# Regrouping and moving the adaLN modulation folds, and reordering the final-norm sums and output stores at the kernel's tail

A Trainium2 kernel in raw Bass, reviewed for correctness before it was run.

## The reference

~~~python
import jax
import jax.numpy as jnp
from jax import lax
import numpy as np
D_MODEL = 1024
BATCH = 1
SEQ = 512
DEPTH = 2
RET_HEADS = 4
RET_DK = 128
RET_DV = 256
RET_CHUNK = 128
SWA_Q_HEADS = 16
SWA_KV_HEADS = 2
SWA_HEAD_DIM = 64
WINDOW = 128
SWA_BLOCK = 128
D_FF = 2816
ROPE_THETA = 10000.0
NORM_EPS = 1e-6
MAX_POS_OFFSET = 1024
N_MOD = 9
RET_QK_WIDTH = RET_HEADS * RET_DK
RET_V_WIDTH = RET_HEADS * RET_DV
SWA_Q_WIDTH = SWA_Q_HEADS * SWA_HEAD_DIM
SWA_KV_WIDTH = SWA_KV_HEADS * SWA_HEAD_DIM
IN_SPLITS = (RET_QK_WIDTH, RET_QK_WIDTH, RET_V_WIDTH, RET_V_WIDTH, SWA_Q_WIDTH, SWA_KV_WIDTH, SWA_KV_WIDTH, D_MODEL, D_MODEL)
IN_COLS = sum(IN_SPLITS)
kernel_name = 'hybrid_retention_swa_macaron_adaln'
def rmsnorm(x, gain):
    xf = x.astype(jnp.float32)
    y = xf * lax.rsqrt(jnp.mean(xf * xf, axis=-1, keepdims=True) + NORM_EPS)
    return (y * gain.astype(jnp.float32)).astype(x.dtype)
def modulate(h, shift, scale):
    return h * (1 + scale[:, None, :]) + shift[:, None, :]
def swiglu(h, w_up, w_down):
    gate, up = jnp.split(h @ w_up, 2, axis=-1)
    return (jax.nn.silu(gate) * up) @ w_down
def rope_tables(positions, dim):
    inv_freq = 1.0 / (ROPE_THETA ** (jnp.arange(0, dim, 2, dtype=jnp.float32) / dim))
    ang = positions.astype(jnp.float32)[..., None] * inv_freq
    return jnp.cos(ang), jnp.sin(ang)
def apply_rope(x, cos, sin):
    xf = x.astype(jnp.float32)
    x1, x2 = jnp.split(xf, 2, axis=-1)
    c = cos[:, :, None, :]
    s = sin[:, :, None, :]
    return jnp.concatenate([x1 * c - x2 * s, x2 * c + x1 * s], axis=-1).astype(x.dtype)
def head_groupnorm(y):
    mu = jnp.mean(y, axis=-1, keepdims=True)
    var = jnp.mean(jnp.square(y - mu), axis=-1, keepdims=True)
    return (y - mu) * lax.rsqrt(var + NORM_EPS)
def chunkwise_retention(q, k, v):
    B, T, H, dk = q.shape
    dv = v.shape[-1]
    C = RET_CHUNK
    N = T // C
    f32 = jnp.float32
    log_gamma = jnp.log1p(-(2.0 ** (-5.0 - jnp.arange(H, dtype=f32))))
    qc = (q.astype(f32) * (dk ** -0.5)).reshape(B, N, C, H, dk)
    kc = k.astype(f32).reshape(B, N, C, H, dk)
    vc = v.astype(f32).reshape(B, N, C, H, dv)
    idx = jnp.arange(C, dtype=f32)
    rel = idx[:, None] - idx[None, :]
    decay_intra = jnp.where(rel[None] >= 0,
                            jnp.exp(jnp.maximum(rel, 0.0)[None] * log_gamma[:, None, None]),
                            0.0)
    scores = jnp.einsum('bnihd,bnjhd->bnhij', qc, kc) * decay_intra[None, None]
    intra = jnp.einsum('bnhij,bnjhe->bnihe', scores, vc)
    zeta = jnp.exp((C - 1 - idx)[None, :] * log_gamma[:, None])
    xi = jnp.exp((idx + 1)[None, :] * log_gamma[:, None])
    chunk_kv = jnp.einsum('bnjhd,hj,bnjhe->nbhde', kc, zeta, vc)
    gamma_chunk = jnp.exp(C * log_gamma)[None, :, None, None]
    def step(state, kv_n):
        return state * gamma_chunk + kv_n, state
    _, prev_states = lax.scan(step, jnp.zeros((B, H, dk, dv), f32), chunk_kv)
    cross = jnp.einsum('bnihd,nbhde,hi->bnihe', qc, prev_states, xi)
    return (intra + cross).reshape(B, T, H, dv)
def sliding_window_gqa_sinks(q, k, v, sinks):
    B, T, Hq, d = q.shape
    Hkv = k.shape[2]
    G = Hq // Hkv
    C = SWA_BLOCK
    N = T // C
    qb = q.reshape(B, N, C, Hkv, G, d)
    kb = k.reshape(B, N, C, Hkv, d)
    vb = v.reshape(B, N, C, Hkv, d)
    pad = jnp.zeros_like(kb[:, :1])
    k2 = jnp.concatenate([jnp.concatenate([pad, kb[:, :-1]], axis=1), kb], axis=2)
    v2 = jnp.concatenate([jnp.concatenate([pad, vb[:, :-1]], axis=1), vb], axis=2)
    scores = jnp.einsum('bnikgd,bnjkd->bkgnij', qb, k2).astype(jnp.float32) * (d ** -0.5)
    qi = jnp.arange(C)[:, None] + C
    kj = jnp.arange(2 * C)[None, :]
    rel = qi - kj
    band = (rel >= 0) & (rel < WINDOW)
    blk_valid = (jnp.arange(N)[:, None, None] > 0) | (kj >= C)[None]
    mask = band[None] & blk_valid
    scores = jnp.where(mask, scores, -jnp.inf)
    sink = jnp.broadcast_to(sinks.astype(jnp.float32).reshape(Hkv, G)[None, :, :, None, None, None],
                            scores.shape[:-1] + (1,))
    logits = jnp.concatenate([scores, sink], axis=-1)
    m = jnp.max(logits, axis=-1, keepdims=True)
    p = jnp.exp(logits - m)
    probs = p[..., :-1] / jnp.sum(p, axis=-1, keepdims=True)
    out = jnp.einsum('bkgnij,bnjkd->bnikgd', probs.astype(v.dtype), v2)
    return out.reshape(B, T, Hq * d)
def hybrid_mixer(h, cos_r, sin_r, cos_s, sin_s, w_in, sinks, w_branch_ret, w_branch_swa, w_out):
    B, T, _ = h.shape
    offsets = np.cumsum(IN_SPLITS)[:-1]
    rq, rk, rv, rg, sq, sk, sv, gate_r, gate_s = jnp.split(h @ w_in, offsets, axis=-1)
    rq = apply_rope(rq.reshape(B, T, RET_HEADS, RET_DK), cos_r, sin_r)
    rk = apply_rope(rk.reshape(B, T, RET_HEADS, RET_DK), cos_r, sin_r)
    ret = chunkwise_retention(rq, rk, rv.reshape(B, T, RET_HEADS, RET_DV))
    ret = head_groupnorm(ret).reshape(B, T, RET_V_WIDTH).astype(h.dtype)
    ret = jax.nn.silu(rg) * ret
    branch_ret = ret @ w_branch_ret
    sq = apply_rope(sq.reshape(B, T, SWA_Q_HEADS, SWA_HEAD_DIM), cos_s, sin_s)
    sk = apply_rope(sk.reshape(B, T, SWA_KV_HEADS, SWA_HEAD_DIM), cos_s, sin_s)
    sv = sv.reshape(B, T, SWA_KV_HEADS, SWA_HEAD_DIM)
    branch_swa = sliding_window_gqa_sinks(sq, sk, sv, sinks) @ w_branch_swa
    merged = jax.nn.sigmoid(gate_r) * branch_ret + jax.nn.sigmoid(gate_s) * branch_swa
    return merged @ w_out
def setup_inputs(seed: int = 0) -> dict:
    key = jax.random.key(seed)
    ks = jax.random.split(key, 20)
    f32 = jnp.float32
    def dense(k, shape, fan_in, mult=1.0):
        return jax.random.normal(k, shape, f32) * (mult * fan_in ** -0.5)
    def gains(k, shape):
        return 1.0 + 0.05 * jax.random.normal(k, shape, f32)
    x = jax.random.normal(ks[0], (BATCH, SEQ, D_MODEL), f32)
    c = jax.random.normal(ks[1], (BATCH, D_MODEL), f32)
    offset = jax.random.randint(ks[2], (BATCH, 1), 0, MAX_POS_OFFSET, dtype=jnp.int32)
    positions = (offset + jnp.arange(SEQ, dtype=jnp.int32)[None, :]).astype(jnp.int32)
    return {
        'x': x,
        'c': c,
        'positions': positions,
        'norm_ffn1': gains(ks[3], (DEPTH, D_MODEL)),
        'norm_mix': gains(ks[4], (DEPTH, D_MODEL)),
        'norm_ffn2': gains(ks[5], (DEPTH, D_MODEL)),
        'final_norm': gains(ks[6], (D_MODEL,)),
        'w_ada': dense(ks[7], (DEPTH, D_MODEL, N_MOD * D_MODEL), D_MODEL, 0.5),
        'b_ada': 0.02 * jax.random.normal(ks[8], (DEPTH, N_MOD * D_MODEL), f32),
        'ffn1_w_up': dense(ks[9], (DEPTH, D_MODEL, 2 * D_FF), D_MODEL),
        'ffn1_w_down': dense(ks[10], (DEPTH, D_FF, D_MODEL), D_FF),
        'ffn2_w_up': dense(ks[11], (DEPTH, D_MODEL, 2 * D_FF), D_MODEL),
        'ffn2_w_down': dense(ks[12], (DEPTH, D_FF, D_MODEL), D_FF),
        'w_in': dense(ks[13], (DEPTH, D_MODEL, IN_COLS), D_MODEL),
        'sinks': jax.random.normal(ks[14], (DEPTH, SWA_Q_HEADS), f32),
        'w_branch_ret': dense(ks[15], (DEPTH, RET_V_WIDTH, D_MODEL), RET_V_WIDTH),
        'w_branch_swa': dense(ks[16], (DEPTH, SWA_Q_WIDTH, D_MODEL), SWA_Q_WIDTH),
        'w_out': dense(ks[17], (DEPTH, D_MODEL, D_MODEL), D_MODEL),
    }
def reference(x, c, positions, norm_ffn1, norm_mix, norm_ffn2, final_norm, w_ada, b_ada,
              ffn1_w_up, ffn1_w_down, ffn2_w_up, ffn2_w_down, w_in, sinks,
              w_branch_ret, w_branch_swa, w_out):
    cos_r, sin_r = rope_tables(positions, RET_DK)
    cos_s, sin_s = rope_tables(positions, SWA_HEAD_DIM)
    c_act = jax.nn.silu(c)
    for l in range(DEPTH):
        mod = c_act @ w_ada[l] + b_ada[l]
        sh1, sc1, g1, sh2, sc2, g2, sh3, sc3, g3 = jnp.split(mod, N_MOD, axis=-1)
        h = modulate(rmsnorm(x, norm_ffn1[l]), sh1, sc1)
        x = x + 0.5 * g1[:, None, :] * swiglu(h, ffn1_w_up[l], ffn1_w_down[l])
        h = modulate(rmsnorm(x, norm_mix[l]), sh2, sc2)
        x = x + g2[:, None, :] * hybrid_mixer(h, cos_r, sin_r, cos_s, sin_s, w_in[l], sinks[l],
                                              w_branch_ret[l], w_branch_swa[l], w_out[l])
        h = modulate(rmsnorm(x, norm_ffn2[l]), sh3, sc3)
        x = x + 0.5 * g3[:, None, :] * swiglu(h, ffn2_w_up[l], ffn2_w_down[l])
    return rmsnorm(x, final_norm)
_drawn_inputs = setup_inputs
def setup_inputs(seed=0):
    import zlib
    import numpy as np
    out = dict(_drawn_inputs(seed))
    spreads = {}
    factors = {'norm_ffn1': 5.276, 'norm_mix': 3.673, 'norm_ffn2': 5.129, 'sinks': 38.052}
    for name, (base, spread) in spreads.items():
        noise = np.random.default_rng([zlib.crc32(name.encode()), seed]).standard_normal(out[name].shape)
        drawn = base * np.exp(spread * noise) if base else spread * noise
        out[name] = jnp.asarray(drawn.astype(out[name].dtype))
    for name, factor in factors.items():
        out[name] = (out[name] * factor).astype(out[name].dtype)
    return out
~~~

## The kernel before

This version passed the check below.

Parts that the change does not touch are left out, as marked.

~~~python
import numpy as np
import concourse.bass as bass
from concourse import mybir
from contextlib import ExitStack, contextmanager
D, T, DEPTH, P = 1024, 512, 2, 128
FF = 2816
KT = D // P
TT = T // P
FT = FF // P
HALF = FT // 2
RH, DV = 4, 256
QH, HD = 16, 64
EPS = 1e-6
MOD_TILES = 9 * KT
RQ, RK, RG, SQ, SK, SV, GR, GS = 0, 4, 16, 24, 32, 33, 34, 42
RV_COL = 1024
UP_UNIT, DOWN_UNIT = KT * P, HALF * P
HALF_PAIRS = HALF + KT // 2
FFN_PAIRS = 2 * HALF_PAIRS
V_PAIRS = 4
KV_PAIR = FFN_PAIRS
V0 = KV_PAIR + 1
HEAD0 = V0 + V_PAIRS
GATE_S0 = HEAD0 + 3 * RH
GATE_R0 = GATE_S0 + KT
OUT0 = GATE_R0 + KT
FFN2 = OUT0 + KT // 2
LAYER_PAIRS = FFN2 + FFN_PAIRS
UNGATED = V_PAIRS
LAYER_GATED = LAYER_PAIRS - UNGATED
JOBS, FIRST_JOBS = 36, 8
SCALE_PE, SHIFT_PE, FIRST_BUFS = 6, 4, 9
ACT_COPIES, FIRST_AHEAD = (5, 6, 7), 3
HALF_JOBS = HALF + KT // 2 - 2
GATE_JOBS, MIX_JOBS = HALF - 2, HALF + 4
FOLDS = 4
LAYER_SPLITS = 4 * KT
LAYER_ROPES = 1 + 4 * RH
LAYER_SIDES = 1 + 6 * RH
ADDED = KT - 2
H_IN_A = 2 * KT - HALF
LAYER_SHIFTS = 10
LAYER_USED = 2 + (KT - 1) + 2
LAG, SPREAD_AT = 3, 2
LAYER_STEPS, FIRST_PAIR_STEPS = 142, 13
TWO_PI = 6.283185307179586
RET_BLOCKS = ((0,), (1, 3), (2,))
RET_PARTS = len(RET_BLOCKS)
RET_AT = {0: (0, 0), 1: (1, 0), 3: (1, T - P), 2: (0, 0)}
RET_TO = {0: 0, 1: 1, 3: 1, 2: 2}
C1 = 6.28125
C2 = float(np.float32(TWO_PI - C1).view(np.uint32) & 0xFFFFF000)
C2 = float(np.array(int(C2), np.uint32).view(np.float32))
C3 = float(np.float32(TWO_PI - C1 - C2))
ROUND = 12582912.0
MASKED = -1e30
K_ID, K_COL = 0, P
K_FOLD = K_COL + 8
K_DECAY = K_FOLD + P
K_MASK = K_DECAY + RH * T
K_ALL = K_MASK + 2 * T
# ... lines 62 to 84 left out
def decoder(nc, x, c, positions, norm_ffn1, norm_mix, norm_ffn2, final_norm, w_ada, b_ada,
# ... lines 86 to 88 left out
    ACT, ALU, AX = mybir.ActivationFunctionType, mybir.AluOpType, mybir.AxisListType
    ctx = ExitStack()
    with ctx:
        def sb(name, shape, dtype):
            return ctx.enter_context(nc.sbuf_tensor("sb_" + name, shape, dtype))
        def sem(name):
            return ctx.enter_context(nc.semaphore(name))
        XV = sb("x_or_values", [P, KT, T], F)
# ... lines 97 to 101 left out
        K = sb("consts", [P, K_ALL], F)
        cos_r, sin_r = sb("cos_r", [P, T], F), sb("sin_r", [P, T], F)
        cos_s, sin_s = sb("cos_s", [P, T], F), sb("sin_s", [P, T], F)
        pos_i, pos_f = sb("pos_i", [P, T], I32), sb("pos_f", [P, T], F)
        vcols = sb("vector_cols", [P, 64 + 2 * MOD_TILES], F)
        c_act = sb("c_act", [P, KT], F)
        mod = sb("mod", [P, MOD_TILES], F)
        gain = sb("gain", [P, KT], F)
        half_gate = sb("half_gate", [P, KT], F)
        sink = sb("sinks", [P, DEPTH * QH], F)
        sm = sb("small", [P, 128], F)
        scratch = sb("scratch", [P, 12544], F)
# ... lines 114 to 147 left out
        V = XV[:, :, :].rearrange("p (h e) t -> p h (e t)", h=RH).rearrange("p h (t e) -> p h t e", e=DV)
# ... lines 149 to 157 left out
        pA = [ctx.enter_context(nc.psum_tensor(f"ps_proj{s}", [P, T], F)) for s in range(2)]
        pM = ctx.enter_context(nc.psum_tensor("ps_mid", [P, 4, T], F))
        pO = ctx.enter_context(nc.psum_tensor("ps_o", [P, T], F))
        pS = ctx.enter_context(nc.psum_tensor("ps_small", [P, T], F))
# ... lines 162 to 164 left out
        x_spill = nc.dram_tensor("x_spill", [P, KT * T], F, kind="Internal").ap()
# ... lines 166 to 226 left out
        def gated_no(l, off):
            return l * LAYER_GATED + (off if off < V0 else off - UNGATED)
        def job_no(l, q):
            return l * JOBS + q - FIRST_JOBS
        def fold_no(l, n):
            return FOLDS * l + n
        GATE_FOLD, MIX_FOLD, REST_FOLD, NEXT_FOLD = 0, 1, 2, 3
        NORM_SPLIT = {"ffn1": 0, "mix": KT, "ret": 2 * KT, "ffn2": 3 * KT}
        NORM_NO = {"ffn1": 0, "mix": 1, "ret": 2, "ffn2": 3}
        MOD_COL = {"ffn1": 0, "mix": 3 * KT, "ffn2": 6 * KT}
        GAIN_COL = {"ffn1": 8, "mix": 24, "ffn2": 40, "final": 56}
        FFN = (("ffn1", 0), ("ffn2", FFN2))
        STAGE = {"ffn1": 0, "mix": 1, "ffn2": 2}
        SHIFT_NO = {"ffn1": 0, "mix": 4, "ffn2": 6}
        USED_NO = {"ffn1": 0, "mix": 2, "ffn2": KT + 1}
        SHIFT_FOLD = {"mix": MIX_FOLD, "ffn2": MIX_FOLD}
# ... lines 243 to 275 left out
        def _(sp):
            sp.dma_start(K[:, 0:K_DECAY], consts[:, 0:K_DECAY]).then_inc(const_in, 16)
            sp.dma_start(vec_rows[0:8, 0, :], c.rearrange("b (k p) -> (b k) p", p=P)).then_inc(const_in, 16)
            def load(b, s, src, k=KT, carried=False, shifts=None):
                sp.wait_ge(lo_ready, 2 * b + s + 1)
                if shifts is not None:
                    sp.sem_inc(carrier["sp"], 1)
                    sp.wait_ge(shift_read, shifts + s + 1)
# ... lines 284 to 302 left out
            def tables():
                sp.dma_start(K[:, K_DECAY:], consts[:, K_DECAY:]).then_inc(tables_in, 16)
                sp.dma_start(sink[:, :], sinks.rearrange("l h -> (l h)").unsqueeze(0).broadcast_to([P, DEPTH * QH])).then_inc(tables_in, 16)
            for n in range(2 * KT):
                if n == FIRST_AHEAD:
# ... lines 308 to 318 left out
            tables()
            with sp.Fori(0, DEPTH) as l:
                with sp.If(l > 0):
                    for s in range(2):
                        load(pair_no(l, 0), s, up_v[0][l, s, 0], carried=True)
# ... lines 324 to 340 left out
                    load(b + 2, 1, in_v[l, RG + 1 + 2 * i])
                with sp.Fori(0, KT) as m:
                    load(pair_no(l, GATE_S0) + m, 0, in_v[l, GS + m])
                    load(pair_no(l, GATE_S0) + m, 1, sq_v["swa"][l, m])
                for first, end in ((0, 4), (4, KT)):
                    with sp.Fori(first, end) as m:
                        load(pair_no(l, GATE_R0) + m, 0, in_v[l, GR + m])
                        load(pair_no(l, GATE_R0) + m, 1, sq_v["ret"][l, m])
                    if first == 0:
                        sp.wait_ge(split_lo, LAYER_SPLITS * l + NORM_SPLIT["ffn2"])
                        sp.wait_ge(x_out, 16 * (l + 1))
                        sp.dma_start(XV[:, :, :].rearrange("p k t -> p (k t)"), x_spill).then_inc(x_back, 16)
                with sp.Fori(0, KT // 2) as j:
                    for s in range(2):
                        load(pair_no(l, OUT0) + j, s, sq_v["out"][l, 2 * j + s])
                ffn_loads(l, 1, 0)
                ffn_loads(l, 1, 1)
            for n in range(TT):
                sp.wait_ge(o_first, n + 1)
                sp.wait_ge(o_last, n + 1)
                sp.dma_start(out[0].rearrange("(t p) d -> p t d", p=P)[:, n, :], out_tok[:, n, :]).then_inc(stored, 16)
            sp.wait_ge(stored, 16 * TT)
        @block.gpsimd
        def _(pool):
            st = Steps(pool, pool_step)
            pool.wait_ge(const_in, 16 * 2)
            pool.wait_ge(vec_in, 16 * (5 + DEPTH))
            pool.tensor_copy(pos_f[:, :], pos_i[:, :]).then_inc(pos_done, 1)
            pool.wait_ge(pos_done, 1)
            pool.wait_ge(unit_done, 2 * HALF + 3)
            angle_tmp = pos_i[:, :].bitcast(F)
            angles(pool, st, 0, cos_r[:, :], sin_r[:, :], angle_tmp).then_inc(ang_done_r, 1)
            pool.wait_ge(ang_done_r, 1)
            angles(pool, st, 2, cos_s[:, :], sin_s[:, :], angle_tmp).then_inc(ang_done_s, 1)
            def add_squares(no, k):
                pool.wait_ge(sq_ready, KT * no + k + 1)
                if k > 1:
                    pool.wait_ge(sq_used, ADDED * no + k - 1)
                pool.sem_inc(carrier["pool"], 1)
                pool.tensor_tensor(square_sum, square_sum, squares[:, k % 2, :], ALU.add).then_inc(sq_used, 1)
            def shift_products(l, name, b, p, ready, value, between=lambda: None):
                pool.wait_ge(ready, value)
# ... lines 383 to 386 left out
                for s in range(2):
                    if s:
                        between()
                    no, acc = shift_no(l, name) + 2 * p + s, shift_acc[2 * p + s]
                    if not isinstance(no, int) or no > 0:
                        pool.wait_ge(shift_made, no)
                    pool.wait_ge(landed[s], 16 * (b + p + 1))
# ... lines 394 to 403 left out
                    pool.tensor_tensor(acc, shift_tmp[:, 0:P], shift_tmp[:, P:2 * P], ALU.add).then_inc(shift_made, 1)
            with st.loop(0, DEPTH, LAYER_SHIFTS * 2) as l:
                for k in range(1, ADDED):
                    add_squares(3 * l + 1, k)
                shift_products(l, "mix", pair_no(l, KV_PAIR), 0, mod_done, fold_no(l, MIX_FOLD) + 2,
                               lambda: add_squares(3 * l + 1, ADDED))
                pool.wait_ge(ss_ready, 3 * l + 2)
                pool.sem_inc(carrier["pool"], 1)
                pool.memset(k_all[:, :, 0:P], 0.0).then_inc(k_zero, 1)
# ... lines 413 to 451 left out
        def _(act):
# ... lines 453 to 456 left out
            for l in range(DEPTH):
                act.dma_start(vec_rows[0:MOD_TILES, 1 + l, :], b_ada[l].rearrange("(k p) -> k p", p=P)).then_inc(vec_in, 16)
            act.dma_start(pos_i[:, :], positions.broadcast_to([P, T])).then_inc(vec_in, 16)
            act.wait_ge(c_ps, 1)
# ... lines 461 to 465 left out
            def square(no, k, s, ready, value):
                act.wait_ge(ready, value)
                if not isinstance(no, int):
                    act.wait_ge(ss_ready, no)
                if not isinstance(k, int) or k >= 3:
                    act.wait_ge(sq_used, ADDED * no + k - 2)
                to = square_sum if isinstance(k, int) and k == 0 else squares[:, s, :]
                act.activation(to, XV[:, k, :], ACT.Square).then_inc(sq_ready, 1)
            def trig(cos, sin, col, done):
                act.wait_ge(done, 1)
                st.mark(act.activation(cos[:, :], sin[:, :], ACT.Abs))
                st.wait()
# ... lines 478 to 482 left out
            def load_job(l, q):
                for s in range(2):
                    act.wait_ge(ada_used, 2 * job_no(l, q) + s + 1)
                    act.dma_start(ada_raw[s], ada_v[l, q, s]).then_inc(ada_in[s], 16)
            def load_next_layers_job(l, n):
                with act.If(l < DEPTH - 1):
                    next_l = nc.s_assert_within(l + 1, 1, DEPTH - 1, skip_runtime_bounds_check_because="the last layer does not come here")
                    for s in range(2):
                        act.wait_ge(ada_used, 2 * job_no(l, JOBS + n) + s + 1)
                        act.dma_start(ada_raw[s], ada_v[next_l, n, s]).then_inc(ada_in[s], 16)
            def final_scale(k):
# ... lines 494 to 541 left out
            def ffn(l, f):
                name, first = FFN[f]
                for half in range(2):
# ... lines 545 to 574 left out
                    else:
# ... lines 576 to 578 left out
                        up(HALF - 1, DOWN_UNIT, own)
                    def down(j, n_next, load=None):
                        end = half == 1 and isinstance(j, int) and j > 0
                        for s in range(2):
# ... lines 583 to 644 left out
            with act.Fori(0, DEPTH) as l:
# ... lines 646 to 764 left out
                ffn(l, 1)
            act.wait_ge(rstd_ready, 4 * DEPTH + 1)
            for n in range(TT):
                act.wait_ge(y_last, n + 1)
                act.activation(out_tok[:, n, T:2 * T], last_banks[n][:, :], ACT.Copy, scale=rstd[:, n:n + 1]).then_inc(o_last, 1)
        @block.vector
        def _(dve):
# ... lines 772 to 785 left out
            def ada_sum_job(l, q, slot):
# ... lines 787 to 805 left out
                dve.reduce_sum(ada_part[:, bass.ds(8 * slot, 8)], ada_turned.rearrange("p (j r) -> p j r", r=32), AX.X).then_inc(ada_part_done, 1)
            def ada_store(fold, q, n, bias):
                dve.wait_ge(ada_fold, fold + 1)
                for a in range(4):
# ... lines 810 to 912 left out
            def halve_gate(l, name):
                at = MOD_COL[name] + 2 * KT
                dve.wait_ge(mod_done, fold_no(l, {"ffn1": GATE_FOLD, "mix": MIX_FOLD, "ffn2": REST_FOLD}[name]) + 2)
                st.mark(dve.tensor_scalar(half_gate[:, :], mod[:, at:at + KT], 0.5, None, ALU.mult))
                st.wait()
                dve.sem_inc(carrier["dve"], 1)
            def ffn(l, f):
                name, first = FFN[f]
                for half in range(2):
                    b0, g0 = pair_no(l, first + half * HALF_PAIRS), gated_no(l, first + half * HALF_PAIRS)
                    a0 = FT * (2 * l + f) + HALF * half
                    q0 = FIRST_JOBS + HALF_JOBS * half
                    def up(i, n_next, jobs=None, split_first=True):
                        b, g = b0 + i, g0 + i
# ... lines 927 to 937 left out
                    def own_job(n):
                        n = HALF_JOBS * half + n
                        ada_sum_job(l, FIRST_JOBS + n, n)
                    def next_layers_job(n):
                        with dve.If(l < DEPTH - 1):
                            ada_sum_job(l, JOBS + n, n)
                    if half == 0:
                        if f:
                            first_pairs(l, f)
                        else:
                            with dve.If(l > 0):
                                made = st.made
                                first_pairs(l, f)
                                assert st.made - made == FIRST_PAIR_STEPS
                            with dve.If(l < 1):
                                up(0, UP_UNIT)
                                up(1, UP_UNIT)
                                split_weights(b0 + 3, 0, UP_UNIT)
                        job = (lambda n: next_layers_job(n - 3)) if f else (lambda n: own_job(n - 2))
                        up(2, UP_UNIT, (lambda n: ada_sum_job(l, JOBS - 1, JOBS - 1 - FIRST_JOBS)) if f else job, False)
                        with st.loop(3, HALF - 1, 0) as i:
                            up(i, UP_UNIT, job)
                        up(HALF - 1, DOWN_UNIT, job)
                        if f:
                            last = FIRST_JOBS + GATE_JOBS + MIX_JOBS
                            ada_store(fold_no(l, REST_FOLD), last, JOBS - last, MOD_TILES * l + 2 * last)
                        if f == 0:
                            ada_store(fold_no(l, GATE_FOLD), FIRST_JOBS, GATE_JOBS, MOD_TILES * l + 2 * FIRST_JOBS)
                        else:
                            with dve.If(l < DEPTH - 1):
                                ada_store(fold_no(l, NEXT_FOLD), 0, FIRST_JOBS, nc.s_assert_within(
                                    MOD_TILES * (l + 1), MOD_TILES, MOD_TILES * (DEPTH - 1),
                                    skip_runtime_bounds_check_because="the last layer does not come here"))
                        halve_gate(l, name)
                    else:
                        own = None if f else own_job
                        with st.loop(0, HALF - 1, 0) as i:
                            up(i, UP_UNIT, own)
                        up(HALF - 1, DOWN_UNIT, own)
                    mixed = FIRST_JOBS + GATE_JOBS
                    def down(j, n_next):
                        first, end = half == 1 and isinstance(j, int) and j == 0, half == 1 and isinstance(j, int) and j > 0
                        no = 3 * l + (3 if f else 1)
                        for s in range(2):
                            add_gated(s, g0 + HALF + j, b0 + HALF + j, 2 * j + s)
                            if end:
                                in_next_layer(dve, l, f, lambda: split_weights(b0 + HALF + j + 1, s, n_next))
                            else:
                                split_weights(b0 + HALF + j + 1, s, n_next)
                            if first and s == 0:
                                if f == 0:
                                    ada_store(fold_no(l, MIX_FOLD), mixed, MIX_JOBS, MOD_TILES * l + 2 * mixed)
                                    dve.wait_ge(mod_done, fold_no(l, MIX_FOLD) + 2)
                                    gain_of(l, "mix", no)
                                else:
                                    with dve.If(l < DEPTH - 1):
                                        dve.wait_ge(mod_done, fold_no(l, NEXT_FOLD) + 2)
                                        gain_of(next_layer(l), "ffn1", no)
                            if half == 1:
                                in_next_layer(dve, l, f, lambda: scaled_lo(no, 2 * j + s))
                    down(0, DOWN_UNIT)
                    first_own = HALF - 2 + 2 * half
                    if f == 0:
                        own_job(first_own)
                    with st.loop(1, KT // 2 - 1, 0) as j:
                        down(j, DOWN_UNIT)
                        if f == 0:
                            own_job(first_own + j)
                    down(KT // 2 - 1, UP_UNIT)
                    if f == 0 and half == 0:
                        own_job(first_own + KT // 2 - 1)
            def rope(no, side_no, ps, cos, sin, outs, s=None):
                dve.wait_ge(swapped, side_no + 1)
                dve.wait_ge(rope_done, no + 1)
                first = dve.tensor_tensor(work, ps[:, :], cos[:, :], ALU.mult)
                if s is None:
                    st.mark(first)
                else:
                    first.then_inc(bank_free[s], 1)
                st.mark(dve.tensor_tensor(side, side, sin[:, :], ALU.mult))
                st.wait()
                for to, p0, p1 in outs:
                    last = dve.tensor_tensor(to, work[p0:p1], side[p0:p1], ALU.add)
                last.then_inc(rope_done, 1)
            def maxima(no, l, i, t, half, w):
                dve.wait_ge(scores, no + 1)
                mask = K[:, K_MASK + T * half:K_MASK + T * (half + 1)]
                dve.tensor_tensor(probs[w].rearrange("p (a t) -> p a t", a=2), pM[:, 0:2, :],
                                  mask.unsqueeze(1).broadcast_to([P, 2, T]), ALU.add).then_inc(masked, 1)
                dve.wait_ge(masked, no + 1)
# ... lines 1028 to 1049 left out
            def swa_out(no, tile):
                dve.wait_ge(o_hi, no + 1)
                dve.tensor_tensor(Alo[:, KT + tile, :], pO[:, :], Ahi[:, KT + tile, :].bitcast(F), ALU.subtract).then_inc(o_done, 1)
            def first_sum(n, acc, tile, done):
                col = c_act[:, n % KT:n % KT + 1]
                dve.wait_ge(first_in[n], 16)
# ... lines 1056 to 1059 left out
                else:
                    dve.wait_ge(first_step, n)
                    ins = dve.scalar_tensor_tensor(acc, tile, col, acc, ALU.mult, ALU.add)
                ins.then_inc(done if n % KT == KT - 1 else first_step, 1)
                if n == KT - 1:
                    dve.wait_ge(done, 1)
                    dve.sem_inc(first_step, 1)
            def x_normed(k):
# ... lines 1068 to 1072 left out
                dve.tensor_tensor(xn[:, k, :], XV[:, k, :], pO[:, :], ALU.mult).then_inc(xn_done, 1)
            def first_columns(rows, n, at, bank, done, col):
                dve.wait_ge(first_used, done)
                diag = first_diag[:, 0:n * P].rearrange("p (m c) -> p m c", c=P)
                st.mark(dve.tensor_tensor(diag, rows.rearrange("p (m c) -> p m c", c=P), ident.unsqueeze(1).broadcast_to([P, n, P]), ALU.mult))
# ... lines 1078 to 1094 left out
            dve.wait_ge(cols_ps, 1)
            dve.tensor_copy(vcols[:, :], pS[:, 0:64 + 2 * MOD_TILES]).then_inc(cols_done, 1)
            dve.wait_ge(cols_done, 1)
            first_columns(pM[:, 2:4, :].rearrange("p a t -> p (a t)")[:, 0:SCALE_PE * P], SCALE_PE, KT, pA[0], KT, scale_col).then_inc(scale_mod, 1)
# ... lines 1099 to 1124 left out
            with st.loop(0, DEPTH, LAYER_STEPS) as l:
# ... lines 1126 to 1192 left out
                def middle(i):
# ... lines 1194 to 1220 left out
                    split_weights(b + 3, 1, UP_UNIT)
                def decay(i, part):
                    dve.wait_ge(st_ps, RET_PARTS * numbers(i)[3] + part + 1)
                    for n in RET_BLOCKS[part]:
                        w, (bank, at) = T - P * n, RET_AT[n]
# ... lines 1226 to 1300 left out
                ffn(l, 1)
            rstd_of(TT, 1.0 / D, ss_ready, 3 * DEPTH + 1)
            dve.wait_ge(rstd_ready, 4 * DEPTH + 1)
            for n in range(TT):
                dve.wait_ge(y_first, n + 1)
                dve.tensor_scalar(out_tok[:, n, 0:T], pM[:, n, :], rstd[:, n:n + 1], None, ALU.mult).then_inc(o_first, 1)
        @block.tensor
        def _(pe):
# ... lines 1309 to 1320 left out
            for k in range(FIRST_AHEAD):
                first_rows(k, scale_rows)
            pe.wait_ge(x_in, 16)
            for k in range(KT):
                if k >= 2:
                    if k - 2 in ACT_COPIES:
                        pe.wait_ge(xt_act, ACT_COPIES.index(k - 2) + 1)
                    else:
                        pe.wait_ge(xt_done, k - 1)
                for t in range(TT):
                    last = pe.transpose(pA[k % 2][:, P * t:P * (t + 1)], xtok[:, t, P * k:P * (k + 1)], ident)
                last.then_inc(xt_ps, 1)
            pe.wait_ge(vec_in, 16 * (5 + DEPTH))
            pe.transpose(pS[:, 0:64], vec_rows[0:64, 0, :], ident[0:64, 0:64])
            for n in range(DEPTH):
                last = pe.transpose(pS[:, 64 + MOD_TILES * n:64 + MOD_TILES * (n + 1)], vec_rows[0:MOD_TILES, 1 + n, :],
                                    ident[0:MOD_TILES, 0:MOD_TILES])
            last.then_inc(cols_ps, 1)
            def sum_squares(no):
                for part, tile in enumerate((square_sum, squares[:, 1, :])):
                    if part == 0:
                        pe.wait_ge(sq_used, ADDED * (no + 1))
                    else:
                        pe.wait_ge(sq_ready, KT * no + KT)
                    for t in range(TT):
                        last = pe.matmul(pS[:, t:t + 1], tile[:, P * t:P * (t + 1)], ones,
                                         start=(part == t == 0), stop=(part == 1), skip_group_check=True)
                last.then_inc(ss_ready, 1)
            def product(bank, s, k, hi, lo, first, last):
                w = slice(P * k, P * (k + 1))
                pe.matmul(bank, Whi[s][:, w], hi, start=first, stop=False)
                pe.matmul(bank, Whi[s][:, w], lo, start=False, stop=False)
                return pe.matmul(bank, Wlo[s][:, w], hi, start=False, stop=last)
            def h_tile(k):
                return Hhi[:, k, :], Hlo[:, k, :]
            def a_tile(k):
                return Ahi[:, k, :], Alo[:, k, :]
            def start_unit(b, g, s):
                pe.wait_ge(lo_ready, 2 * b + s + 3)
                pe.wait_ge(bank_free[s], g + 1)
            def unit(b, g, s, tiles, at=0, n=KT, waits={}, used=(), after={}, bank=None, freed=None):
                start_unit(b, g if freed is None else freed, s)
                bank = pA[s][:, :] if bank is None else bank
                for k in range(n):
                    if k in waits:
                        pe.wait_ge(*waits[k])
# ... lines 1367 to 1377 left out
            def first_pair(l, name, b, g, used=(), sums_first=False):
                no = stage_no(l, name)
                def spread():
                    spread_rstd(4 * l + NORM_NO[name], pO, 0).then_inc(rb_ready, 1)
                unit(b, g, 0, h_tile, waits={k: (gx_lo, KT * no + k + 1) for k in range(KT)}, after={2: lambda: sum_squares(no)})
                if sums_first:
                    shift_sums(l, name, 0)
                unit(b, g, 1, h_tile, used=used, after={SPREAD_AT: spread})
                if not sums_first:
                    shift_sums(l, name, 0)
            def fold_jobs(fold, end, slot, n):
                pe.wait_ge(ada_part_done, end)
                pe.matmul(pC[:, 0:8 * n], fold_rows, ada_part[:, 8 * slot:8 * (slot + n)], start=True, stop=True).then_inc(ada_fold, 1)
# ... lines 1391 to 1416 left out
            def ffn(l, f):
                name, first = FFN[f]
                for half in range(2):
                    b0, g0 = pair_no(l, first + half * HALF_PAIRS), gated_no(l, first + half * HALF_PAIRS)
                    a0 = FT * (2 * l + f) + HALF * half
                    q0 = FIRST_JOBS + HALF_JOBS * half
                    def tile(k):
                        return normalised(name, k)
# ... lines 1425 to 1445 left out
                    if half == 0:
                        if f:
                            deferred_pairs()
                        else:
                            with pe.If(l > 0):
                                deferred_pairs()
                            with pe.If(l < 1):
                                pair_by_tile()
                                for p in range(1, 3):
                                    for s in range(2):
                                        unit(b0 + p, g0 + p, s, tile)
                    with pe.Fori(0 if half else 3, HALF) as i:
                        for s in range(2):
                            unit(b0 + i, g0 + i, s, tile)
                    def down(j, between=lambda: None):
                        for s in range(2):
                            unit(b0 + HALF + j, g0 + HALF + j, s, a_tile, 0, HALF,
                                 {0: (act_lo, a0 + HALF), HALF - 1: (act_lo, a0 + HALF + 1)})
                            if s == 0:
                                between()
                    def fold_next():
                        with pe.If(l < DEPTH - 1):
                            pe.wait_ge(mod_done, fold_no(l, REST_FOLD) + 2)
                            fold_jobs(fold_no(l, NEXT_FOLD), job_no(l, JOBS + FIRST_JOBS), 0, FIRST_JOBS)
                    mixed, rest = GATE_JOBS, GATE_JOBS + MIX_JOBS
                    if half == 0:
                        if f:
                            fold_jobs(fold_no(l, REST_FOLD), job_no(l, JOBS), rest, JOBS - FIRST_JOBS - rest)
                        down(0, fold_next if f else (lambda: fold_jobs(fold_no(l, GATE_FOLD), job_no(l, FIRST_JOBS + mixed), 0, mixed)))
                        with pe.Fori(1, KT // 2) as j:
                            down(j)
                    elif f == 0:
                        down(0, lambda: fold_jobs(fold_no(l, MIX_FOLD), job_no(l, FIRST_JOBS + rest), mixed, MIX_JOBS))
                        with pe.Fori(1, KT // 2) as j:
                            down(j)
                    else:
                        with pe.Fori(0, KT // 2) as j:
                            down(j)
            def swa_scores(no, t, half):
                for n in range(2):
                    blk = 2 * half + n
                    for a in range(2):
                        p = slice(HD * a, HD * (a + 1))
                        last = pe.matmul(pM[:, a, 256 * n:256 * (n + 1)], sq[p, t, P * blk:P * (blk + 1)],
                                         k_cur[p, P * blk:P * (blk + 2)], start=True, stop=True)
                last.then_inc(scores, 1)
            def swa_transposes(no, w, half):
                pe.wait_ge(p_ready, no + 1)
                for a in range(2):
                    for n in range(0 if half else 1, 4):
# ... lines 1496 to 1500 left out
            def swa_values(no, half):
# ... lines 1502 to 1508 left out
                return last
            with pe.Fori(0, DEPTH) as l:
                ffn(l, 0)
                first_pair(l, "mix", pair_no(l, KV_PAIR), gated_no(l, KV_PAIR), range(KT - 1), True)
                pe.wait_ge(shift_cols, shift_no(l, "mix") // 2 + 1)
                for j in range(2 * V_PAIRS):
# ... lines 1515 to 1521 left out
                    for t in range(TT):
                        if j == 4:
                            pe.wait_ge(v_done, 2 * TT * l + t + 1)
                        for kk in range(2):
                            k = 2 * (j % 4) + kk
                            if j < 4 and t == 0:
                                pe.wait_ge(split_lo, LAYER_SPLITS * l + NORM_SPLIT["mix"] + k + 1)
                            w, tok = slice(T * kk, T * (kk + 1)), slice(P * t, P * (t + 1))
                            pe.matmul(pM[:, t, :], Hhi[:, k, tok], Whi[s][:, w], start=(k == 0), stop=False)
                            pe.matmul(pM[:, t, :], Hhi[:, k, tok], Wlo[s][:, w], start=False, stop=False)
                            last = pe.matmul(pM[:, t, :], Hlo[:, k, tok], Whi[s][:, w], start=False, stop=(k == KT - 1))
                        if j % 4 == 3 and t < TT - 1:
                            last.then_inc(v_ps, 1)
                    last.then_inc(unit_done, 1)
# ... lines 1536 to 1564 left out
                def tail(i, unit_0, unit_1, values_first):
                    b, g, rope0, n0 = numbers(i)
                    h0, o0 = 4 * n0, 2 * n0
                    def ret_scores(part):
                        for n in RET_BLOCKS[part]:
                            w, (bank, at) = T - P * n, RET_AT[n]
                            last = pe.matmul(pM[:, bank, at:at + w], rk[:, P * n:P * (n + 1)], rq[:, P * n:T], start=True, stop=True)
                        last.then_inc(st_ps, 1)
                    def ret_values(part):
                        pe.wait_ge(st_done, RET_PARTS * n0 + part + 1)
                        for n in RET_BLOCKS[part]:
                            w, (bank, at) = T - P * n, RET_AT[n]
                            for e in range(2):
                                last = pe.matmul(pM[:, 2 + e, P * n:T], v_cur[:, n, P * e:P * (e + 1)], ret_s[RET_TO[n]][:, at:at + w],
                                                 start=(part == 0), stop=(part == RET_PARTS - 1))
                        return last
                    probs_read(h0 + 1)
# ... lines 1582 to 1596 left out
                    if values_first:
                        swa_values(h0 + 3, 1).then_inc(o_ps, 1)
                    for part in range(RET_PARTS - 1):
                        ret_values(part)
                    ret_values(RET_PARTS - 1).then_inc(y_ps, 1)
                    if not values_first:
                        swa_values(h0 + 3, 1).then_inc(o_ps, 1)
                def variance(i):
# ... lines 1605 to 1628 left out
                unit(b + 1, g + 1, 1, a_tile, KT)
                with pe.Fori(2, KT) as m:
                    unit(b + m, g + m, 0, h_tile)
                    unit(b + m, g + m, 1, a_tile, KT)
                b, g = pair_no(l, GATE_R0), gated_no(l, GATE_R0)
                with pe.Fori(0, KT) as m:
                    unit(b + m, g + m, 0, h_tile)
                    unit(b + m, g + m, 1, a_tile, 0, KT, {0: (split_lo, LAYER_SPLITS * l + NORM_SPLIT["ffn2"])})
                b, g = pair_no(l, OUT0), gated_no(l, OUT0)
                def out(j):
                    for s in range(2):
                        unit(b + j, g + j, s, a_tile, KT, KT, {0: (mg_lo, KT * (l + 1)), KT - 1: (mg_lo, KT * (l + 1) + 1)})
                with pe.Fori(0, KT // 2) as j:
                    out(j)
                ffn(l, 1)
            def turn(bank, n, k, first):
                return pe.transpose(bank[:, P * (k - first):P * (k - first + 1)], XV[:, k, P * n:P * (n + 1)], ident)
            half = KT // 2
            for k in range(half):
                pe.wait_ge(z_ready, k + 1)
                for n in range(TT):
                    last = turn(pM[:, n, :], n, k, 0)
                    if k == half - 1:
                        last.then_inc(y_first, 1)
            sum_squares(3 * DEPTH)
            for s in range(2):
                pe.wait_ge(bank_free[s], LAYER_GATED * DEPTH + 1)
            for n in range(TT):
                if n == TT - 1:
                    pe.wait_ge(rstd_ready, 4 * DEPTH + 1)
                for k in range(half, KT):
                    pe.wait_ge(z_ready, k + 1)
                    last = turn(last_banks[n], n, k, half)
                last.then_inc(y_last, 1)
_INS = ['x', 'c', 'positions', 'norm_ffn1', 'norm_mix', 'norm_ffn2', 'final_norm', 'w_ada', 'b_ada',
        'ffn1_w_up', 'ffn1_w_down', 'ffn2_w_up', 'ffn2_w_down', 'w_in', 'sinks', 'w_branch_ret',
        'w_branch_swa', 'w_out']
def kernel(**inputs):
    import concourse.bacc as bacc
    from concourse.bass_utils import run_bass_kernel_spmd
    nc = bacc.Bacc("TRN2", target_bir_lowering=False, num_devices=1, dynamic_dma_scratch_size=1024)
    arrays = {f"in_{n}": np.ascontiguousarray(inputs[n]) for n in _INS}
    arrays["in_consts"] = constants()
    args = [nc.dram_tensor(n, a.shape, mybir.dt.from_np(a.dtype), kind="ExternalInput").ap() for n, a in arrays.items()]
    args.append(nc.dram_tensor("out_0", (1, T, D), mybir.dt.float32, kind="ExternalOutput").ap())
# ... lines 1674 to 1677 left out
~~~

## The change

The gate fold now takes 8 jobs and the mix fold 16, so the first FFN's gate no longer waits for the last job of the up phase. The fold for the next layer's first modulation columns moves from the start to the end of the second FFN's first down phase, on both the tensor and the vector engine, so that `halve_gate` and the down phase start earlier. At the tail, the sum of squares is split around the first transposes so that the final reciprocal norm is ready sooner. Each token tile is stored in two halves, so the vector engine's half can leave before the scalar engine's half is written.

~~~diff
--- before.py
+++ after.py
@@ -31,9 +31,9 @@
 JOBS, FIRST_JOBS = 36, 8
 SCALE_PE, SHIFT_PE, FIRST_BUFS = 6, 4, 9
 ACT_COPIES, FIRST_AHEAD = (5, 6, 7), 3
 HALF_JOBS = HALF + KT // 2 - 2
-GATE_JOBS, MIX_JOBS = HALF - 2, HALF + 4
+GATE_JOBS, MIX_JOBS = HALF - 3, HALF + 5
 FOLDS = 4
 LAYER_SPLITS = 4 * KT
 LAYER_ROPES = 1 + 4 * RH
 LAYER_SIDES = 1 + 6 * RH
@@ -355,12 +355,12 @@
                         load(pair_no(l, OUT0) + j, s, sq_v["out"][l, 2 * j + s])
                 ffn_loads(l, 1, 0)
                 ffn_loads(l, 1, 1)
             for n in range(TT):
-                sp.wait_ge(o_first, n + 1)
-                sp.wait_ge(o_last, n + 1)
-                sp.dma_start(out[0].rearrange("(t p) d -> p t d", p=P)[:, n, :], out_tok[:, n, :]).then_inc(stored, 16)
-            sp.wait_ge(stored, 16 * TT)
+                for done, at in ((o_first, 0), (o_last, T)):
+                    sp.wait_ge(done, n + 1)
+                    sp.dma_start(out[0, P * n:P * (n + 1), at:at + T], out_tok[:, n, at:at + T]).then_inc(stored, 16)
+            sp.wait_ge(stored, 16 * 2 * TT)
         @block.gpsimd
         def _(pool):
             st = Steps(pool, pool_step)
             pool.wait_ge(const_in, 16 * 2)
@@ -962,13 +962,8 @@
                             last = FIRST_JOBS + GATE_JOBS + MIX_JOBS
                             ada_store(fold_no(l, REST_FOLD), last, JOBS - last, MOD_TILES * l + 2 * last)
                         if f == 0:
                             ada_store(fold_no(l, GATE_FOLD), FIRST_JOBS, GATE_JOBS, MOD_TILES * l + 2 * FIRST_JOBS)
-                        else:
-                            with dve.If(l < DEPTH - 1):
-                                ada_store(fold_no(l, NEXT_FOLD), 0, FIRST_JOBS, nc.s_assert_within(
-                                    MOD_TILES * (l + 1), MOD_TILES, MOD_TILES * (DEPTH - 1),
-                                    skip_runtime_bounds_check_because="the last layer does not come here"))
                         halve_gate(l, name)
                     else:
                         own = None if f else own_job
                         with st.loop(0, HALF - 1, 0) as i:
@@ -1005,8 +1000,13 @@
                             own_job(first_own + j)
                     down(KT // 2 - 1, UP_UNIT)
                     if f == 0 and half == 0:
                         own_job(first_own + KT // 2 - 1)
+                    if f and half == 0:
+                        with dve.If(l < DEPTH - 1):
+                            ada_store(fold_no(l, NEXT_FOLD), 0, FIRST_JOBS, nc.s_assert_within(
+                                MOD_TILES * (l + 1), MOD_TILES, MOD_TILES * (DEPTH - 1),
+                                skip_runtime_bounds_check_because="the last layer does not come here"))
             def rope(no, side_no, ps, cos, sin, outs, s=None):
                 dve.wait_ge(swapped, side_no + 1)
                 dve.wait_ge(rope_done, no + 1)
                 first = dve.tensor_tensor(work, ps[:, :], cos[:, :], ALU.mult)
@@ -1335,18 +1335,20 @@
             for n in range(DEPTH):
                 last = pe.transpose(pS[:, 64 + MOD_TILES * n:64 + MOD_TILES * (n + 1)], vec_rows[0:MOD_TILES, 1 + n, :],
                                     ident[0:MOD_TILES, 0:MOD_TILES])
             last.then_inc(cols_ps, 1)
-            def sum_squares(no):
-                for part, tile in enumerate((square_sum, squares[:, 1, :])):
+            def sum_squares(no, parts=(0, 1)):
+                for part in parts:
+                    tile = squares[:, 1, :] if part else square_sum
                     if part == 0:
                         pe.wait_ge(sq_used, ADDED * (no + 1))
                     else:
                         pe.wait_ge(sq_ready, KT * no + KT)
                     for t in range(TT):
                         last = pe.matmul(pS[:, t:t + 1], tile[:, P * t:P * (t + 1)], ones,
                                          start=(part == t == 0), stop=(part == 1), skip_group_check=True)
-                last.then_inc(ss_ready, 1)
+                if part:
+                    last.then_inc(ss_ready, 1)
             def product(bank, s, k, hi, lo, first, last):
                 w = slice(P * k, P * (k + 1))
                 pe.matmul(bank, Whi[s][:, w], hi, start=first, stop=False)
                 pe.matmul(bank, Whi[s][:, w], lo, start=False, stop=False)
@@ -1470,11 +1472,13 @@
                     mixed, rest = GATE_JOBS, GATE_JOBS + MIX_JOBS
                     if half == 0:
                         if f:
                             fold_jobs(fold_no(l, REST_FOLD), job_no(l, JOBS), rest, JOBS - FIRST_JOBS - rest)
-                        down(0, fold_next if f else (lambda: fold_jobs(fold_no(l, GATE_FOLD), job_no(l, FIRST_JOBS + mixed), 0, mixed)))
+                        down(0, (lambda: None) if f else (lambda: fold_jobs(fold_no(l, GATE_FOLD), job_no(l, FIRST_JOBS + mixed), 0, mixed)))
                         with pe.Fori(1, KT // 2) as j:
                             down(j)
+                        if f:
+                            fold_next()
                     elif f == 0:
                         down(0, lambda: fold_jobs(fold_no(l, MIX_FOLD), job_no(l, FIRST_JOBS + rest), mixed, MIX_JOBS))
                         with pe.Fori(1, KT // 2) as j:
                             down(j)
@@ -1643,15 +1647,17 @@
                 ffn(l, 1)
             def turn(bank, n, k, first):
                 return pe.transpose(bank[:, P * (k - first):P * (k - first + 1)], XV[:, k, P * n:P * (n + 1)], ident)
             half = KT // 2
+            sum_squares(3 * DEPTH, (0,))
             for k in range(half):
+                if k == half // 2:
+                    sum_squares(3 * DEPTH, (1,))
                 pe.wait_ge(z_ready, k + 1)
                 for n in range(TT):
                     last = turn(pM[:, n, :], n, k, 0)
                     if k == half - 1:
                         last.then_inc(y_first, 1)
-            sum_squares(3 * DEPTH)
             for s in range(2):
                 pe.wait_ge(bank_free[s], LAYER_GATED * DEPTH + 1)
             for n in range(TT):
                 if n == TT - 1:
~~~

## The check

The check is the build for the chip, then a run in the instruction-level simulator with its race detector on. The run must end, and the outputs must be finite and agree with the reference within bounds. The ways it can end:

A. it passes
B. a data race: two accesses to the same memory (SBUF, PSUM or DRAM) that nothing orders, a PSUM bank conflict among them
C. a semaphore race: a wait that different increments can meet, or an increment or clear that is not ordered with a wait and can change what the wait sees
D. deadlock or hang: instructions wait on each other for ever, whether the build finds the cycle, the simulator stops, or the run times out
E. NaN or inf turns up in an output or on the way
F. wrong values: finite, but they differ from the reference by more than the check allows
G. a read of memory that was never written or still holds another tile's data, or an access out of bounds
H. the build refuses the kernel: no space, an operand or instruction that the hardware rules do not allow, or a check of the builder such as low-precision accumulation
I. the chip stops the program with an error

## The review, before the run

**Fold boundaries.**
- Each job makes two `mod` columns. GATE now covers jobs 8–15 (columns 16–31), MIX jobs 16–31 (32–63), and REST jobs 32–35 (64–71). `GATE_JOBS + MIX_JOBS` stays 24.
- `halve_gate` for ffn1 needs 16–23, which GATE covers. The mix scale (32–39) is read by `gain_of(l, "mix", no)` only after `mod_done` reaches MIX+2. The ffn2 gate (64–71) is still in REST.
- Columns 32 and 33 now arrive with MIX instead of GATE. No shown reader takes them between the two folds.

**Job counts.**
- PE waits `ada_part_done >= job_no(l, 16)`, which is 36l+8. DVE runs own jobs 0–8 in `up(2)`..`up(10)`, so the value is reached.
- MIX waits 36l+24: 9 + 4 + 11 jobs precede it.
- Layer 0 adds 28 + 8 = 36, so layer 1's base holds.

**New overlap at GATE.** PE may now read `ada_part` slots 0–7 while DVE writes slot 8 in the last up step. Columns 0:64 and 64:72 are disjoint. REST already allowed the same pattern (slots 24–27 read while low slots are written).

**Width of `pC`.** MIX now writes `pC[:, 0:128]`, where it was 120. The definition of `pC` is not shown. A view of exactly 120 columns would refuse the build or touch a neighbour. A 512-column bank leaves room, but no visible line closes this.

**NEXT fold on PE.**
- It runs after `down(3)` of half 0 and waits `mod_done >= REST+2`, so `pC` has been read before it is overwritten.
- It also waits for all eight next-layer jobs, which DVE finished in `up(3)`..`up(10)`.

**NEXT store on DVE.**
- It follows the last `add_gated`, so PE has finished `down(3)` and needs nothing more from DVE. There is no cycle.
- `ada_fold` and `mod_done` still advance GATE, MIX, REST, NEXT, reaching 4 and 5 in layer 0. The last layer skips NEXT on both engines under the same condition.
- The consumer, `dve.wait_ge(mod_done, fold_no(l, NEXT_FOLD) + 2)` in half 1's `down(0)`, comes later in DVE order.
- `ada_part` slots 0–7 are rewritten only in the next layer, after DVE has waited on `ada_fold`.
- The next `sum_squares` is ordered behind the store through x, `sq_ready` and `sq_used`.

**Step counter.** `ada_store` already stood under `dve.If` ahead of a `st.wait()` in `halve_gate`. Had it marked steps, the layer that skips it would have stalled before the change. Moving it leaves `LAYER_STEPS` alone.

**Split sum of squares.**
- `start` is true only at part 0, t 0. The turns between the parts write `pM`, not `pS`. The Trainium skill's PSUM page says a first matmul clears bits only in its own bank, so part 1 still accumulates.
- `ss_ready` rises once, in part 1. Default calls loop (0, 1) and end with `part` = 1, as before.
- Part 0 waits `sq_used >= 42` and part 1 `sq_ready >= 56`. Both come from ACT and Pool after the last down units, and neither shown path waits for a turn.
- An earlier `ss_ready` means DVE may read `pS` during turns k = 2, 3, which is a different bank. The turn into the fourth last bank still waits `rstd_ready`. DVE's copy out of `pM` still waits `y_first`.

**`out_tok` placement.** DVE may now write it while the later k = 3 turns read `XV`. The old order already let it write while turns k = 4..7 read `XV`. For `n` = 2, an alias with `XV` would have raced then, so the earlier pass argues against one.

**Output stores.**
- `out[0, P*n:P*(n+1), at:at+T]` names the same tokens as the old rearrange. T = 512 is half of D.
- DVE writes 0:T and `o_first` guards it. ACT writes T:2T and `o_last` guards it.
- Eight DMAs of 16 give 128 = `16 * 2 * TT`, and only the full total is awaited.

**Numerics.** The same sums are taken in the same order. Only the grouping of columns changes.

**Least trusted:** the 128-column MIX fold into the unseen `pC`, then the hidden aliases of `out_tok`.

A 90%, B 3%, C 1%, D 2%, E 0.5%, F 1.5%, G 0.5%, H 1.5%, I 0%.

Forecast: A.

## The result

The version passed the check. It also gave the right result on a Trainium2 chip.

## An earlier try

An earlier version of this change read memory that it had not written, or went out of bounds:

~~~text
RuntimeError: Attempt to read data for sbuf tensor sb_mod (id: 26) accessed memory that's partially uninitialized
~~~

From that version to this one:

~~~diff
--- before.py
+++ after.py
@@ -26,19 +26,19 @@
 OUT0 = GATE_R0 + KT
 FFN2 = OUT0 + KT // 2
 LAYER_PAIRS = FFN2 + FFN_PAIRS
 UNGATED = V_PAIRS
 LAYER_GATED = LAYER_PAIRS - UNGATED
 JOBS, FIRST_JOBS = 36, 8
 SCALE_PE, SHIFT_PE, FIRST_BUFS = 6, 4, 9
 ACT_COPIES, FIRST_AHEAD = (5, 6, 7), 3
 HALF_JOBS = HALF + KT // 2 - 2
-GATE_JOBS, MIX_JOBS = HALF - 3, HALF + 4
+GATE_JOBS, MIX_JOBS = HALF - 3, HALF + 5
 FOLDS = 4
 LAYER_SPLITS = 4 * KT
 LAYER_ROPES = 1 + 4 * RH
 LAYER_SIDES = 1 + 6 * RH
 ADDED = KT - 2
 H_IN_A = 2 * KT - HALF
 LAYER_SHIFTS = 10
 LAYER_USED = 2 + (KT - 1) + 2
 LAG, SPREAD_AT = 3, 2
~~~

## Which parts matter

Each of these was run through the same check:

- the change without its part at lines 35 to 35 (from `GATE_JOBS, MIX_JOBS = HALF - 2, HALF + 4`) of the kernel before: passed the check
- the change without its part at lines 359 to 970 (from `sp.wait_ge(o_first, n + 1)`) of the kernel before: deadlocked ("DeadlockException: Deadlock detected! / simulate(): machine quiescent with 9 timeline(s) still parked — deadlock: /   core 0 I-11218: parked on SemWait { wait: SyncWait { sync_type: semaphore, id: 107, ant_name: Some("lo_ready"), wait_mode: sem_ge_reg, wait_value: None, wait_reg: Some("SP_tmp_832") }, receive_overhead_ns: 0 }")

## Why

**Fold boundaries (an earlier try decides).**
- Each job yields two `mod` columns. GATE now covers jobs 8–15 (columns 16–31), MIX jobs 16–31 (32–63), and REST jobs 32–35 (64–71).
- `"ffn2": 6 * KT` puts that stage's shift at 48–55 and its scale at 56–63. Its gate is at 64–71, the columns `halve_gate` reads.
- The earlier try had 8 + 15 = 23. MIX then ended at column 61, and `last = FIRST_JOBS + GATE_JOBS + MIX_JOBS` became 31. Columns 62 and 63 moved to REST, which runs only inside the second FFN.
- The run reported `sbuf tensor sb_mod` as "partially uninitialized". Only those two columns changed fold between that try and the passing version, so an early read of the ffn2 scale fits. The reading instruction is not in the lines shown.
- The sum cannot exceed 24 either. At half 1's `down(0)`, PE waits for `job_no(l, FIRST_JOBS + rest)`, and exactly 9 + 4 + 11 = 24 own jobs precede it. A 25th job comes from `own_job(first_own)`, which follows DVE's `down(0)`. That `down(0)` holds the MIX `ada_store`, which waits for the same fold. A sum of 25 would therefore close a cycle (counted, not run).
- Restoring 9 and 15 alone passed. The new split is thus not needed for correctness, and the other parts do not depend on it.

**The NEXT fold (a run with a part left out decides).**
- In the passing version PE runs `fold_next()` after the loop over `down(j)`. DVE runs the matching `ada_store` after `down(KT // 2 - 1, UP_UNIT)`.
- Leaving out lines 359 to 970 kept DVE's old NEXT store. DVE's added store, which is inserted after line 970, and PE's fold both stayed at their new, later places.
- DVE's order was then the REST store, the old NEXT store, `halve_gate`, and `down(0)` onwards. PE's order was the REST fold, `down(0)` to `down(3)`, then `fold_next()`.
- By that order DVE waits in the old store at `dve.wait_ge(ada_fold, fold + 1)` for a fold that PE reaches only after `down(3)`. PE's `down(1)` waits in `start_unit` on `lo_ready` for weights that DVE splits in its own `down(0)`, which stands after the old store.
- The message's one printed waiter is a register-held wait on `lo_ready` with `SP_tmp_832`. A load waiting for the same unsplit buffer fits that. The other eight timelines are not printed.
- The guard is `l < DEPTH - 1`, so only layer 0 takes this path.
- That run also restored the old output stores. The version before used them and passed, so they do not explain the stall.

**Reuse of `pC` and `ada_part`.**
- `fold_next` waits for `mod_done` at `fold_no(l, REST_FOLD) + 2`, so the REST result has been used first.
- The eight next-layer jobs come from `up(3)` to `up(10)`. Their slots are not rewritten until the next layer, after DVE has waited for the fold.
- The 128-column MIX fold passed, so the unseen `pC` is wide enough.

**Split sum of squares.** `start=(part == t == 0)` is true once, and the turns in between write `pM`, not `pS`. `ss_ready` still rises once, in part 1. A start on part 1 would have cleared the bank's written bits and dropped part 0's sums (not run).

**Stores.** `o_first` guards columns 0 to T and `o_last` guards T to 2T. Eight transfers of 16 meet `16 * 2 * TT` = 128. Keeping `16 * TT` would have let SP finish early (not run).

**Not settled.** No run isolates the store split, the split sum, or PE's move alone. The bodies of `gain_of` and `split_weights` and the layout of `pC` and `out_tok` are not shown.

## On a chip

The version also gave the right result on a Trainium2 chip, so what stays open is whether other timings would expose an order that these runs did not exercise. For the stores, the Trainium skill's page "DMA: Bandwidth & Descriptors" says an intermediate semaphore value does not tell which bytes have landed; the code waits only for the full 128. For the other changes nothing shown goes beyond that one result.

## The review in hindsight

The forecast was right. The deciding step was the NEXT fold: "It follows the last `add_gated`, so PE has finished `down(3)` and needs nothing more from DVE. There is no cycle." The run that kept DVE's old store ahead of the new one deadlocked, which fits that order being what holds. The review did not say the reverse, that PE's late fold with DVE's early store would be a cycle.

There is one omission, which is not an error. On the boundaries it noted "`GATE_JOBS + MIX_JOBS` stays 24", which rightly leaves the edge between MIX and REST where the passing version had it. It did not ask who needs the top of MIX, columns 56–63, before REST. `MOD_COL` with ffn2 at `6 * KT`, and its gate at `+ 2 * KT`, puts that scale just below REST. This would have made 23 suspect; the earlier try failed with `sb_mod` partially uninitialized.

It had counted "9 + 4 + 11 jobs precede it", which is exactly 24, but did not draw the other bound.

The place it trusted least, the 128-column write into `pC`, held. The constant that sets both boundaries had more behind it. The 1.5% against a bad build was fair, since `pC` could not be seen.

## What to carry to other kernels

When work is regrouped among batches, check both edges of every batch: the last element against its earliest reader, and the batch's wait against the jobs that can have run by then. With a batch one job too short, part of `mod` was still unwritten when it was read. When a producer's step moves later in one engine's program, check whether anything that now runs before it needs work that stands after the consumer's wait on the other engine. Here PE's fold moved later, with DVE's old store left in its early place, deadlocked.
